# A change to a kernel

A Trainium2 kernel in raw Bass. Each change is traced through the code before it is run; then its result is given, and at the end why.

## The inputs

From the reference program:

~~~python
D_MODEL = 1024
BATCH = 1
SEQ = 256
DEPTH = 2
DEC_BATCH = 8
DEC_SEQ = 8
PAST_LEN = 1024
PAGE_SIZE = 128
H_A = 4
DK_A = 64
DV_A = 128
RET_CHUNK = 128
H_B = 4
DH_B = 64
DIL_PATTERNS = ((128, 1), (512, 4), (2048, 16))
WIN_MAX = 2048
H_C = 4
DQK_C = 32
DV_C = 64
H_X = 4
DH_X = D_MODEL // H_X
N_MEM = 256
D_FF = 2816
N_BUCKETS = 32
MAX_DISTANCE = 128
BLOCK = 128
ROPE_BASE = 10000.0
LN_EPS = 1e-5
RMS_EPS = 1e-6
NEG_INF = -1e30
DEEPNORM_ALPHA = (2 * DEPTH) ** 0.25
DEEPNORM_BETA = (8 * DEPTH) ** -0.25
IN_SPLITS = (H_A * DK_A, H_A * DK_A, H_A * DV_A, H_A * DV_A, H_B * DH_B, H_B * DH_B, H_B * DH_B, H_C * 2 * DQK_C, H_C * 2 * DQK_C, H_C * DV_C)
D_IN = sum(IN_SPLITS)
D_MIX = H_A * DV_A + H_B * DH_B + H_C * DV_C
kernel_name = "hybrid_ret_dilated_diff_step"
~~~

The reference program's inputs, by name, type and shape:

~~~text
x_prompt: float32 [1, 256, 1024]
x_sample: float32 [8, 8, 1024]
mem_prompt: float32 [1, 256, 1024]
cache_diff_k: float32 [80, 2, 128, 4, 64]
cache_diff_v: float32 [80, 2, 128, 4, 64]
cache_win_k: float32 [8, 2, 1024, 4, 64]
cache_win_v: float32 [8, 2, 1024, 4, 64]
state_ret: float32 [8, 2, 4, 64, 128]
cache_mem_k: float32 [8, 2, 256, 4, 256]
cache_mem_v: float32 [8, 2, 256, 4, 256]
page_table: int32 [8, 8]
w_in: float32 [2, 1024, 3072]
w_out: float32 [2, 1024, 1024]
diff_lambda: float32 [2, 4, 32]
diff_subln_g: float32 [2, 64]
rel_bias: float32 [32, 8]
w_xq: float32 [2, 1024, 1024]
w_xk: float32 [2, 1024, 1024]
w_xv: float32 [2, 1024, 1024]
w_xo: float32 [2, 1024, 1024]
ffn1_in: float32 [2, 1024, 5632]
ffn1_out: float32 [2, 2816, 1024]
ffn2_in: float32 [2, 1024, 5632]
ffn2_out: float32 [2, 2816, 1024]
ln_g: float32 [2, 4, 1024]
ln_b: float32 [2, 4, 1024]
~~~

## The kernel

This version passes the check below. Parts that the changes do not touch are left out, as marked.

~~~python
import math
from contextlib import ExitStack
import numpy as np
# ... lines 4 to 9 stand in the diff
AX = mybir.AxisListType
P = 128
D = 1024
KD = D // P
SEQ, DB, DT = 256, 8, 8
NS = DB * DT
T = SEQ + NS
L = 2
PAST, PAGE = 1024, 128
NPG = PAST // PAGE
F = 2816
NF = F // P
HX = 4
NH = 2 * HX
NBUCKET = 32
# ... lines 25 to 27 left out
ALPHA = (2 * L) ** 0.25
LN_EPS, RMS_EPS = 1e-5, 1e-6
NEG = -1e30
LOW = -3.0e38
XSCALE = 256.0 ** -0.5
RING = 4
# ... lines 34 to 39 stand in the diff
ITEMS = MIXER + CROSS
NI = len(ITEMS)
# ... lines 42 to 48 stand in the diff
    def __init__(self, sem, per_layer, first=0):
        self.sem, self.per_layer, self.first = sem, per_layer, first
    def upto(self, layer, n):
        return layer * self.per_layer + (self.first + n)
def view(ap, dims):
    ap = ap[:]
    return bass.AP(ap.tensor, ap.offset, [list(ap.ap[0])] + [list(d) for d in dims])
def build(nc, a, o):
    ctx = ExitStack()
    with ctx:
        def sb(name, shape, dt=F32):
            return ctx.enter_context(nc.sbuf_tensor(name, shape, dt))
        def sem(name):
            return ctx.enter_context(nc.semaphore(name))
# ... lines 63 to 77 stand in the diff
        bias_dd = sb("bias_dd", [P, PAST])
        bias_dn = sb("bias_dn", [P, 4, NS])
        bias_wd = sb("bias_wd", [64, WK])
# ... lines 81 to 89 left out
        gate = sb("gate", [P, 2, T])
        params = sb("params", [P, L, 130])
        cur = sb("cur", [P, 130])
        subg = sb("subg", [P, L, 64])
        curg = sb("curg", [P, 64])
        stat = sb("stat", [P, 2, 16])
        small = sb("small", [P, 64])
        bn = sb("bn", [P, 3, 2, 6])
        mean_var = sb("mean_var", [P, 3, 2])
# ... lines 99 to 104 stand in the diff
        memT = hflat[:, 0:2048].rearrange("p (a b) -> p a b", a=KD)
        mkT = hflat[:, 2048:4096].rearrange("p (a b) -> p a b", a=KD)
        mvt = hflat[:, 4096:6144].rearrange("p (a b) -> p a b", a=2)
# ... lines 108 to 110 left out
        qc = tflat[:, 0:2048].rearrange("p (c b r) -> p c b r", c=KD, b=DB)
# ... lines 112 to 136 left out
        lamv = hflat[:, 6320:6320 + 256].rearrange("p (l v d) -> p l v d", l=L, v=4)
# ... lines 138 to 140 left out
        w_ready = [signal(f"w_ready{i}", 16 * SLOTS // RING) for i in range(RING)]
        w_used = signal("w_used", SLOTS, RING)
        k_ready = [signal(f"k_ready{i}", 16 * (4 * NPG + 8)) for i in range(2)]
        v_ready = [signal(f"v_ready{i}", 16 * (4 * NPG + 8)) for i in range(2)]
        const_in = sem("const_in")
        hank_in = sem("hank_in")
        brow_out = sem("brow_out")
        set_pe, set_act, set_dve = sem("set_pe"), sem("set_act"), sem("set_dve")
        dve_step = signal("dve_step", DVE_STEPS)
        own_set = sem("own_set")
# ... lines 151 to 156 stand in the diff
        tok_psum = signal("tok_psum", 8)
        var_done = signal("var_done", 4)
        sd_done = signal("sd_done", 4)
# ... lines 160 to 163 left out
        x_act = signal("x_act", 16, 1)
        x_dve = signal("x_dve", 16, 1)
        fm_psum = signal("fm_psum", 4)
        fm_done = signal("fm_done", 8)
        tm_psum = signal("tm_psum", 8)
# ... lines 169 to 181 stand in the diff
        rt_dve = signal("rt_dve", 2)
        k_decayed = signal("k_decayed", 1)
# ... lines 184 to 206 left out
        out_st = signal("out_st", 32)
# ... lines 208 to 213 left out
        passed = {e: sem(f"passed_{e}") for e in ("sp", "pe", "dve")}
        def wait_apart(eng, name, awaited, value):
            eng.wait_ge(awaited, value)
            eng.sem_inc(passed[name], 1)
        block = ctx.enter_context(nc.Block())
        CONSTS = [(xT[:], "x"), (decay[:], "decay"), (decay_s[:], "decay_s"), (qdec[:], "qdec"),
# ... lines 220 to 224 left out
        def _(sp):
            for dst, name in CONSTS:
                sp.dma_start(dst, a[name]).then_inc(const_in, 16)
            for dst, name, n in ((lamv, "diff_lambda", L * 128), (subg, "diff_subln_g", L * 64)):
                sp.dma_start(view(dst, [[1, n]]), bass.AP(a[name].tensor, 0, [[0, P], [1, n]])).then_inc(const_in, 16)
# ... lines 230 to 232 left out
            for h in range(NH):
                src = bass.AP(a["brow"].tensor, h * NU + OFF - 255, [[1, P], [1, 256]])
                sp.dma_start(hank[:, h, :], src).then_inc(hank_in, 16)
            for h in range(HX):
                for dst, h0 in ((hank_w, 0), (hank_d, HX)):
                    src = bass.AP(a["brow"].tensor, (h0 + h) * NU, [[1, DT], [1, 1032]])
                    sp.dma_start(dst[DT * h:DT * h + DT, :], src).then_inc(hank_in, 16)
            sp.wait_ge(const_in, 16 * (len(CONSTS) + 2))
            with sp.Fori(0, L) as l:
                def page_numbers(g):
                    return [nc.values_load_multi_w_load_instructions(
                        pt[0:1, bass.ds(g * (2 * NPG) + b2 * NPG, NPG)], [mybir.EngineType.SP],
                        min_val=0, max_val=a["dk"].shape[0] - 1)[1] for b2 in range(2)]
                def pages(numbers, what, ready, slot0):
                    for b2 in range(2):
                        for pg in range(NPG):
# ... lines 249 to 258 stand in the diff
                    for b2 in range(2):
                        src = a[name][bass.ds(l, 1), bass.ds(g * 2 + b2, 1)].rearrange("a b p c -> (a b p) c")
                        sp.dma_start(cache[:, slot0 + b2, 0:n], src).then_inc(ready[b2].sem, 16)
                def win_keys(g):
                    pair("wk", s_psum, 4, g, k_ready, 0, 2 * WK)
                def win_values(g):
                    pair("wv", o_psum, 4, g, v_ready, 2, 2 * WK)
                def cross_keys(g, before):
# ... lines 267 to 276 stand in the diff
                             view(fm[:, 2, 0:1], [[4 * T, 2], [1, 2 * T]])).then_inc(out_prj.sem, 16)
                sp.dma_start(o["tm"][bass.ds(l, 1)].rearrange("a p g c -> (a p) g c"),
                             view(tmat(0, P, 0, 1536, 1), [[2048, 3], [1, 512]])).then_inc(out_prj.sem, 16)
                for g in range(1, 4):
                    numbers.append(page_numbers(g))
                    diff_keys(numbers[g], g)
                    if g > 1:
                        diff_values(numbers[g - 1], g - 1)
                win_keys(0)
                diff_values(numbers[3], 3)
# ... lines 287 to 292 left out
                wait_apart(sp, "sp", st_act.sem, st_act.upto(l, 1))
                sp.dma_start(layer_of(o["s_pro"], l), view(s_pro, [[1, 512]])).then_inc(out_st.sem, 16)
                sp.wait_ge(st_dve.sem, st_dve.upto(l, 4))
                sp.dma_start(layer_of(o["s_dec"], l), view(s_dec, [[1, 2048]])).then_inc(out_st.sem, 16)
# ... lines 297 to 299 left out
                cross_keys(1, len(MIXER))
                with sp.Fori(2, 4) as g:
                    cross_keys(g, len(MIXER))
                    cross_values(g - 1, len(MIXER))
                cross_values(3, len(MIXER))
                sp.wait_ge(mk_act.sem, mk_act.upto(l, 8))
# ... lines 306 to 317 stand in the diff
            with pool.Fori(0, L) as l:
                def load(name, r, at, idx):
                    n = a[name].shape[2]
                    pool.wait_ge(w_used.sem, w_used.upto(l, 1 - RING) + at)
                    pool.dma_start(ring[:, r, 0:n],
                                   a[name][bass.ds(l * (a[name].shape[0] // L) + idx, 1)].rearrange("a p c -> (a p) c")
                                   ).then_inc(w_ready[r].sem, 16)
                pos, index = 0, {"w16": 0, "w11": 0}
                for name, count in SEGMENTS:
                    whole = count // RING * RING
                    with pool.Fori(0, whole // RING) as turn:
                        i = turn * RING
                        for j in range(RING):
                            load(name, (pos + j) % RING, i + (pos + j), i + (index[name] + j))
                    for j in range(whole, count):
                        load(name, (pos + j) % RING, pos + j, index[name] + j)
                    pos += count
                    index[name] += count
        @block.tensor
        def _(pe):
            mm = nc.tensor.matmul
# ... lines 339 to 346 stand in the diff
                last = mm(ps[0:NH, i, 0:w], rel, onehot[:, 512 * i:512 * i + w], start=True, stop=True)
            last.then_inc(set_pe, 1)
            pe.wait_ge(hank_in, 16 * (NH + 2 * HX))
            for h in range(NH):
                last = mm(ps[:, 3 + h // 2, 256 * (h % 2):256 * (h % 2) + 256], selJ, hank[:, h, :],
                          start=True, stop=True)
            last.then_inc(set_pe, 1)
            mm(ps[:, 0, :], sel_d, hank_d[:, 0:512], start=True, stop=True)
            mm(ps[:, 1, :], sel_d, hank_d[:, 512:1024], start=True, stop=True)
            mm(ps[:, 2, 0:DT], sel_d, hank_d[:, 1024:1032], start=True, stop=True).then_inc(set_pe, 1)
            pe.wait_ge(set_dve, 4)
            mm(ps[0:64, 0, 0:256], sel_w, hank_w[:, 0:512].rearrange("p (a c) -> p a c", c=16)[:, :, 0:8],
               start=True, stop=True)
            mm(ps[0:64, 1, :], sel_w, hank_w[:, 512:1024], start=True, stop=True)
            mm(ps[0:64, 2, 0:DT], sel_w, hank_w[:, 1024:1032], start=True, stop=True).then_inc(set_pe, 1)
            pe.wait_ge(set_dve, 5)
            with pe.Fori(0, L) as l:
                def slot(pos, add=0):
                    r = w_ready[pos % RING]
                    pe.wait_ge(r.sem, r.upto(l, 16 * (pos // RING + 1)) + add)
                    return ring[:, pos % RING, :]
# ... lines 368 to 381 stand in the diff
                        i = turn * RING
                        for j in range(RING):
                            chunk(j, i)
                    for j in range(whole, NF):
                        chunk(j, 0)
                    pe.wait_ge(gate_done.sem, gate_done.upto(l, NF * (u + 1)))
                def back_to_tokens(u, m):
                    pe.wait_ge(res_done.sem, res_done.upto(l, 8 * u + m + 1))
                    for g in range(3):
                        w = min(P, T - P * g)
# ... lines 392 to 406 stand in the diff
                    back_to_tokens(u, KD - 1)
                def chunks(pos0, src, n, free, even):
                    for m in range(KD):
                        if m % 2 == 0:
                            w = slot(pos0 + m // 2)
                        free(m)
                        for k in range(KD):
                            last = mm(ps[:, m % 2, 0:n], w[:, ((m % 2) * KD + k) * P:((m % 2) * KD + k + 1) * P],
                                      src[:, k, :], start=(k == 0), stop=(k == KD - 1))
                        last.then_inc((w_used if m % 2 else even).sem, 1)
                        yield m
                def project(u, pos0):
# ... lines 419 to 421 left out
                    for m in chunks(pos0, xT, T, free, out_psum):
                        if m:
                            back_to_tokens(u, m - 1)
                    back_to_tokens(u, KD - 1)
# ... lines 426 to 436 left out
                def projections():
# ... lines 438 to 442 left out
                    for n in range(4):
                        for g in range(3):
# ... lines 445 to 452 left out
                            for k in range(KD):
# ... lines 454 to 458 left out
                                if g == 2 and k % 4 == 3:
                                    last.then_inc(w_used.sem, 1)
                            if g < 2:
                                last.then_inc(tm_psum.sem, 1)
                def memory():
# ... lines 464 to 469 left out
                    for n in range(2):
                        for g in range(2):
# ... lines 472 to 475 left out
                            for k in range(KD):
# ... lines 477 to 481 left out
                                if g == 1 and k % 4 == 3:
                                    last.then_inc(w_used.sem, 1)
# ... lines 484 to 490 left out
                def scores(i, first):
# ... lines 492 to 535 left out
                    last.then_inc(s_psum.sem, 1)
# ... lines 537 to 565 left out
                def values(i, first):
# ... lines 567 to 571 left out
                    if kind in ("diff_dec", "win_dec"):
                        nk, rows, w, col, v0 = (8, 128, 32, 64, 256) if kind == "diff_dec" else (6, 64, 16, 32, 0)
                        cache_in(v_ready, n if kind == "diff_dec" else 4 + n)
                        for hp in range(2):
                            for b2 in range(2):
                                at = w * (2 * hp + b2)
# ... lines 578 to 611 left out
                    last.then_inc(o_psum.sem, 1)
# ... lines 613 to 619 left out
                def retention():
                    pe.wait_ge(o_done.sem, o_done.upto(l, len(MIXER)))
# ... lines 622 to 645 left out
                    for h in range(HX):
# ... lines 647 to 649 left out
                        t, at = aT[h % 2], P * h
# ... lines 651 to 661 left out
                    for h in range(HX):
                        at = P * h
# ... lines 664 to 668 left out
                    for h in range(HX):
                        for g in range(2):
                            last = mm(ps[0:64, 0, P * h:P * h + P], kd[:, g, h, :], tmat(0, P, g, 512 + P * h, P),
                                      start=(g == 0), stop=(g == 1))
                    last.then_inc(st_psum.sem, 1)
                    for g, bank in enumerate((1, 4, 5, 2)):
                        for h in range(HX):
                            last = mm(ps[:, bank, P * h:P * h + P],
                                      view(kx[:, h, 2 * g, 0:1], [[1, P]]), tmat(0, NS, 2, 512 + P * h, P),
# ... lines 678 to 684 left out
                    for i, c in enumerate((0, 1, 2, 3, 6, 7)):
                        if i >= 2:
                            pe.wait_ge(y_act.sem, y_act.upto(l, i - 1))
                        for g in range(3):
                            w = min(P, T - P * g)
                            col = P * min(i, 5)
# ... lines 691 to 699 stand in the diff
                pe.wait_ge(fm_done.sem, fm_done.upto(l, 8))
                pe.wait_ge(tm_act.sem, tm_act.upto(l, 3))
                pe.wait_ge(tm_dve.sem, tm_dve.upto(l, 9))
                pe.wait_ge(q_built.sem, q_built.upto(l, 1))
                attention(0, len(MIXER))
                retention()
                project(1, POS_MIX + 12)
                memory()
                back_to_features(1)
                x_ready(2)
# ... lines 710 to 712 left out
                for _ in chunks(POS_MIX + 24, xT, T, free, qx_psum):
                    pass
                pe.wait_ge(qx_act.sem, qx_act.upto(l, 8))
                attention(len(MIXER), NI)
# ... lines 717 to 725 stand in the diff
            fn = nc.scalar.activation
# ... lines 727 to 745 stand in the diff
                    act.wait_ge(par_done.sem, par_done.upto(l, u + 1))
                    fn(tok[:, 1, :], banks(4, 0, P, 1024), ACT.Identity, bias=lnst[:, 1, 2:3],
# ... lines 748 to 757 stand in the diff
                            act.wait_ge(w_used.sem, w_used.upto(l, POS_MIX + 16 + m // 2 + 1))
                        else:
                            act.wait_ge(mk_psum.sem, mk_psum.upto(l, m // 2 + 1))
                        fn(mkT[:, m, :], ps[:, m % 2, 0:256], ACT.Copy).then_inc(mk_act.sem, 1)
                def exponentials(i):
# ... lines 763 to 769 left out
                    for j, (r0, r1, at, w) in enumerate(parts):
                        cross = kind[:5] == "cross"
                        src = banks(b0, r0, r1, 512)[:, at:at + w] if cross else p[r0:r1, at:at + w]
                        last = fn(p[r0:r1, at:at + w], src, ACT.Exp, bias=st[r0:r1, 4 + j:5 + j],
                                  scale=XSCALE if cross else 1.0, accum_out=st[r0:r1, 8 + j:9 + j])
                    last.then_inc(e_done.sem, 1)
                def copies(i):
                    kind, n = ITEMS[i]
                    t = pT[i % 2]
                    for b in range(BATCHES[i]):
                        act.wait_ge(t_psum.sem, t_psum.upto(l, BEFORE[i] + b + 1))
                        if kind == "diff_dec":
                            last = (fn(t[:, 512 * b:512 * b + 512], ps[:, 6, :], ACT.Copy) if b < 2 else
                                    fn(t[0:NS, 1024:1152], ps[0:NS, 6, 0:P], ACT.Copy))
                        elif kind == "win_dec":
                            fn(t[:, 0:384], ps[:, 6, 0:384], ACT.Copy)
                            last = fn(t[0:NS, 384:448], ps[0:NS, 6, 384:448], ACT.Copy)
                        else:
                            w = {"cross_dec": 128, "cross_pro": 512}.get(kind, 384)
                            last = fn(t[:, 0:w], ps[:, 6, 0:w], ACT.Copy)
                        last.then_inc(t_done.sem, 1)
                def attention(first, end):
                    exponentials(first)
                    for i in range(first, end):
# ... lines 794 to 800 stand in the diff
                        act.wait_ge(w_used.sem, w_used.upto(l, POS_MIX + m // 2 + 1))
                    else:
                        act.wait_ge(fm_psum.sem, fm_psum.upto(l, m // 2 + 1))
                    scale = {0: 64 ** -0.5, 2: 32 ** -0.5}.get(m // 2, 1.0)
                    fn(fm[:, m, :], ps[:, m % 2, 0:T], ACT.Copy, scale=scale).then_inc(fm_done.sem, 1)
                for g in range(3):
                    if g < 2:
                        act.wait_ge(tm_psum.sem, tm_psum.upto(l, 4 + g + 1))
                    else:
                        act.wait_ge(w_used.sem, w_used.upto(l, POS_MIX + 4 + 6))
                    w = min(P, T - P * g)
                    fn(tmat(0, w, g, 1024, 512), ps[0:w, 2 + (6 + g) % 2, :], ACT.Silu).then_inc(tm_act.sem, 1)
                attention(0, len(MIXER))
                for b, dst, scale in ((0, qTp, 1.0), (1, kTp, 0.125)):
                    act.wait_ge(rt_psum.sem, rt_psum.upto(l, b + 1))
                    fn(view(dst, [[1, 512]]), ps[:, b, :], ACT.Copy, scale=scale).then_inc(rt_act.sem, 1)
                for g, bank in ((0, 6), (1, 7), (2, 3)):
                    act.wait_ge(ro_psum.sem, ro_psum.upto(l, 1 if g < 2 else 2))
                    w = min(P, T - P * g)
                    for h in range(HX):
                        last = fn(ytok[0:w, g, P * h:P * h + P], ps[0:w, bank, P * h:P * h + P], ACT.Square,
# ... lines 822 to 824 left out
                fn(view(s_pro, [[1, 512]]), ps[0:64, 0, :], ACT.Copy).then_inc(st_act.sem, 1)
                act.wait_ge(rss_done.sem, rss_done.upto(l, 1))
                fn(small[:, 24:48], small[:, 0:24], ACT.Sqrt).then_inc(rsd_done.sem, 1)
                for i, c in enumerate((0, 1, 2, 3, 6, 7)):
                    act.wait_ge(y_psum.sem, y_psum.upto(l, i + 1))
                    fn(xT[:, c, :], ps[:, i % 2, 0:T], ACT.Copy).then_inc(y_act.sem, 1)
                norm(1, mk_copies)
                act.wait_ge(qc_zero.sem, qc_zero.upto(l, 1))
                for m in range(KD):
                    if m % 2:
                        act.wait_ge(w_used.sem, w_used.upto(l, POS_MIX + 24 + m // 2 + 1))
                    else:
                        act.wait_ge(qx_psum.sem, qx_psum.upto(l, m // 2 + 1))
                    fn(qxT[:, m, :], ps[:, m % 2, 0:SEQ], ACT.Copy)
# ... lines 839 to 846 stand in the diff
            V = nc.vector
            dve.sem_inc(x_dve.sem, 1)
            dve.sem_inc(gate_done.sem, 2)
# ... lines 850 to 860 left out
            dve.wait_ge(const_in, 16 * (len(CONSTS) + 2))
            V.tensor_scalar(yT[:], xT[:], ALPHA, None, ALU.mult)
            dve.wait_ge(set_pe, 1)
            V.tensor_tensor(brow, banks(0, 0, NH, NU), counts, ALU.add).then_inc(set_dve, 1)
            lv = lamv[:, :, :, :]
            own_step(V.tensor_tensor(lamt.rearrange("p (l v d) -> p l v d", l=L, v=2), lv[:, :, 0::2, :], lv[:, :, 1::2, :],
                                     ALU.mult))
            V.tensor_reduce(small[:, 0:4], lamt.rearrange("p (a d) -> p a d", d=32), AX.X, ALU.add).then_inc(set_dve, 1)
# ... lines 869 to 872 left out
            V.tensor_tensor(view(bias_dn[:, 0, 0:1], [[DT, 32], [1, DT]]), view(ps[:, 2, 0:1], [[0, 32], [1, DT]]),
                            view(mask_d[:, 0, 0:1], [[1, 32], [0, DT]]), ALU.add).then_inc(set_dve, 1)
# ... lines 875 to 877 left out
            V.tensor_tensor(view(bias_wn[:, 0, 0:1], [[DT, 32], [1, DT]]), view(ps[0:64, 2, 0:1], [[0, 32], [1, DT]]),
                            view(mask_w[:, 0, 0:1], [[1, 32], [0, DT]]), ALU.add).then_inc(set_dve, 1)
            dve.wait_ge(set_act, 1)
            for i in range(L):
                own_step(V.tensor_tensor(params[:, i, 128:129], small[:, 5 + 2 * i:6 + 2 * i], small[:, 4 + 2 * i:5 + 2 * i],
                                         ALU.subtract))
                own_step(V.tensor_tensor(params[:, i, 128:129], params[:, i, 128:129], lconst[:, i:i + 1], ALU.subtract))
                V.scalar_tensor_tensor(params[:, i, 129:130], lconst[:, 5:6], params[:, i, 128:129], lconst[:, 4:5],
                                       ALU.mult, ALU.add)
                own_step(V.tensor_scalar(subg[:, i, :], subg[:, i, :], lconst[:, 2 + i:3 + i], None, ALU.mult))
            with dve.Fori(0, L) as l:
# ... lines 889 to 895 left out
                        dve.wait_ge(dve_step.sem, dve_step.upto(l, step[0]))
                V.tensor_copy(cur[:], params[:, bass.ds(l, 1), :].rearrange("p a c -> p (a c)"))
# ... lines 898 to 909 stand in the diff
                        for j in range(RING):
                            chunk(j, i)
                    for j in range(whole, NF):
                        chunk(j, 0)
                def statistics(half):
                    for g in range(3):
# ... lines 916 to 926 stand in the diff
                    dve.wait_ge(tok_psum.sem, tok_psum.upto(l, 2 * u + 2))
                    link(statistics(1), alone=True)
                    for g in range(3):
                        w = min(P, T - P * g)
                        last = V.bn_aggr(mean_var[0:w, g, :], bn[0:w, g, :, :].rearrange("p a b -> p (a b)"))
                    link(last)
                    V.tensor_scalar(lnst[:, :, 0], mean_var[:, :, 1], LN_EPS, None, ALU.add).then_inc(var_done.sem, 1)
                    dve.wait_ge(sd_done.sem, sd_done.upto(l, u + 1))
                    link(V.reciprocal(lnst[:, :, 1], lnst[:, :, 1]))
                    V.scalar_tensor_tensor(lnst[:, :, 2], mean_var[:, :, 0], -1.0, lnst[:, :, 1], ALU.mult, ALU.mult)\
                        .then_inc(par_done.sem, 1)
                    for g in (0, 2):
                        w = min(P, T - P * g)
                        last = V.tensor_scalar(tok[0:w, g, :], banks(2 + 2 * g, 0, w, 1024), mean_var[0:w, g, 0:1],
                                               lnst[0:w, g, 1:2], ALU.subtract, ALU.mult)
                    last.then_inc(norm_dve.sem, 1)
                    if fill:
                        fill()
                    for m in range(1, KD, 2):
# ... lines 946 to 956 stand in the diff
                            dve.wait_ge(w_used.sem, w_used.upto(l, pos0 + m // 2 + 1))
                        else:
                            dve.wait_ge(out_psum.sem, out_psum.upto(l, 4 * (u - 1) + m // 2 + 1))
                    return ready
                def token_major(n):
                    for g in range(3):
                        if g < 2:
                            dve.wait_ge(tm_psum.sem, tm_psum.upto(l, 2 * n + g + 1))
                        else:
                            dve.wait_ge(w_used.sem, w_used.upto(l, POS_MIX + 4 + 2 * n + 2))
                        w = min(P, T - P * g)
                        V.tensor_copy(tmat(0, w, g, 512 * n, 512), ps[0:w, 2 + (3 * n + g) % 2, :]).then_inc(tm_dve.sem, 1)
                def rotate():
# ... lines 970 to 972 left out
                    def half(g, i):
                        return view(tmat(0, P, g, 32 * i, 1), [[64, 8], [1, 32]])
                    for g in range(3):
                        for i, (x, t) in enumerate(((0, cos), (1, sin), (0, sin), (1, cos))):
                            last = V.tensor_tensor(rp[i][:, g, :, :], half(g, x), bc(t, g), ALU.mult)
# ... lines 978 to 996 left out
                def maxima(i):
                    kind, n = ITEMS[i]
                    p, st, b0 = prob[i % 2], stat[:, i % 2, :], 3 * (i % 2)
                    if kind[:5] != "cross":
                        wait_apart(dve, "dve", s_psum.sem, s_psum.upto(l, i + 1))
                    else:
                        dve.wait_ge(s_psum.sem, s_psum.upto(l, i + 1))
# ... lines 1004 to 1020 left out
                    else:
# ... lines 1022 to 1024 left out
                        V.tensor_scalar(st[0:r1, 4:4 + k], st[0:r1, 0:k], -XSCALE, None, ALU.mult).then_inc(m_done.sem, 1)
# ... lines 1026 to 1047 left out
                def outputs(i):
                    kind, n = ITEMS[i]
                    dve.wait_ge(o_psum.sem, o_psum.upto(l, i + 1))
# ... lines 1051 to 1082 left out
                def retention():
# ... lines 1084 to 1087 left out
                    V.tensor_tensor(kx[:, :, :, :], view(tmat(0, NS, 2, 256, 1), [[64, HX], [0, DB], [1, 64]]),
                                    view(kmask[:, 0, 0:1], [[DB, HX], [1, DB], [0, 64]]), ALU.mult).then_inc(k_decayed.sem, 1)
# ... lines 1090 to 1094 left out
                    V.tensor_scalar(view(kTs, [[1, 256]]), ps[0:64, 3, 0:256], 0.125, None, ALU.mult).then_inc(rt_dve.sem, 1)
# ... lines 1096 to 1117 left out
                    V.tensor_scalar(small[:, 12:24], small[:, 12:24], 1.0 / P, RMS_EPS, ALU.mult, ALU.add)\
# ... lines 1119 to 1121 left out
                    for g, bank in ((0, 6), (1, 7), (2, 3)):
                        w = min(P, T - P * g)
                        for h in range(HX):
                            V.scalar_tensor_tensor(ytok[0:w, g, P * h:P * h + P], ps[0:w, bank, P * h:P * h + P],
                                                   small[0:w, 36 + 4 * g + h:37 + 4 * g + h],
                                                   tmat(0, w, g, 1024 + P * h, P), ALU.mult, ALU.mult)
                    heads = view(ytok[:, 0, 512:513], [[768, 3], [64, HX], [1, 64]])
                    link(V.tensor_tensor(heads, heads, view(small[:, 24:25], [[HX, 3], [1, HX], [0, 64]]), ALU.mult))
                    V.tensor_tensor(heads, heads, view(curg[:, 0:1], [[0, 3], [0, HX], [1, 64]]), ALU.mult)\
                        .then_inc(y_done.sem, 1)
                def mv_copies():
                    for n in range(2):
                        for g in range(2):
                            if g == 0:
                                dve.wait_ge(mv_psum.sem, mv_psum.upto(l, n + 1))
# ... lines 1137 to 1144 stand in the diff
                token_major(3)
                spread_queries()
                attention(0, len(MIXER))
                retention()
# ... lines 1149 to 1158 stand in the diff
    c = {}
    c["ident"] = np.eye(P, dtype=f)
    c["selJ"] = np.eye(P, dtype=f)[::-1].copy()
# ... lines 1162 to 1171 left out
    half = NBUCKET // 2
    large = half + (np.log(np.maximum(n, 1).astype(f) / half) / math.log(128 / half) * half).astype(np.int32)
    bucket = np.where(n < half, n, np.minimum(large, NBUCKET - 1))
# ... lines 1175 to 1194 left out
    part = np.arange(P) // 64
    pair = np.arange(4)
# ... lines 1197 to 1203 left out
    pos = np.zeros((3, P), f)
    pos[0], pos[1] = np.arange(P), P + np.arange(P)
# ... lines 1206 to 1287 left out
~~~

## The check

Each version is built for the chip and then run in the instruction-level simulator with its race detector on. The run must end, and the outputs must be finite and agree with the reference within bounds. A version can fail by a data race, a semaphore race, a deadlock, NaN or inf, wrong values, a read of memory that it has not written, or a refusal by the build. The simulator fills memory that was never written with NaN and refuses most reads of bytes that still belong to an earlier tile. The race detector takes semaphore waits and drains, with what follows from them, as order. Queue order serves between TensorE's matmuls and transposes, except in the row-tile case below; on another engine it does not order a compute instruction's write after an earlier compute instruction's read, whatever the distance. It also counts as data races, when nothing orders them, two engines on one PSUM bank and 32-partition quadrant, reads included; two matmuls from different row tiles of one tiling mode into one bank and quadrant; and two Pool instructions in which different Q7 cores both read or both write the same 16 partitions, the cores being counted from each operand's start partition. A wait on an engine's compute instruction covers its earlier compute instructions. Most reads of SBUF or PSUM bytes last written under another tensor's name are refused, padding included.

## Change 1, to the kernel above

~~~diff
--- before.py
+++ after.py
@@ -4,6 +4,7 @@
 import concourse.bass as bass
 from concourse import mybir
 F32 = mybir.dt.float32
+F32R = mybir.dt.float32r
 I32 = mybir.dt.int32
 ALU = mybir.AluOpType
 ACT = mybir.ActivationFunctionType
@@ -34,6 +35,7 @@
 SEGMENTS = [("w16", 22), ("w11", 16), ("w16", 32), ("w16", 22), ("w11", 16)]
 SLOTS = sum(n for _, n in SEGMENTS)
 POS_FFN1, POS_MIX, POS_FFN2 = 0, 38, 70
+FFN_SLOTS = NF + 2 * KD
 assert SLOTS % RING == 0
 MIXER = [(k, i) for k in ("diff_dec", "win_dec", "win_pro", "diff_pro") for i in range(4)]
 CROSS = [(k, i) for k in ("cross_dec", "cross_pro") for i in range(4)]
@@ -42,7 +44,6 @@
 BATCHES = [3 if k == "diff_dec" else 1 for k, _ in ITEMS]
 BEFORE = [sum(BATCHES[:i]) for i in range(NI)]
 NB = sum(BATCHES)
-LEAD = 1 + NI - (len(MIXER) + 4)
 DVE_STEPS = 79
 CHUNK_DECAY = [float(np.float32(np.exp(DT * np.log1p(-2.0 ** (-5.0 - h))))) for h in range(HX)]
 class Signal:
@@ -63,15 +64,20 @@
         def signal(name, per_layer, first=0):
             return Signal(sem(name), per_layer, first)
         ring = sb("ring", [P, RING, 2048])
+        cache_at = nc.sbuf_base
         cache = sb("cache", [P, 4, 2048])
+        xT_at = nc.sbuf_base
         xT = sb("xT", [P, KD, T])
         yT = sb("yT", [P, KD, T])
         tok = sb("tok", [P, 3, 1024])
+        hid_at = nc.sbuf_base
         hid = sb("hid", [P, NF, T])
+        fm_at = nc.sbuf_base
         fm = sb("fm", [P, 8, T])
         arena = sb("arena", [P, 4480])
         qd = sb("qd", [P, 2, DB, 64])
         qw = sb("qw", [P, 2, DB, 32])
+        s_dec_at = nc.sbuf_base
         s_dec = sb("s_dec", [P, 4, HX, P])
         s_pro = sb("s_pro", [64, HX, P])
         bias_pro = sb("bias_pro", [P, NH, 256])
@@ -99,6 +105,14 @@
         lnst = sb("lnst", [P, 3, 3])
         pt = sb("pt", [1, DB * NPG], I32)
         ps = ctx.enter_context(nc.psum_tensor("ps", [P, 8, 512], F32))
+        def part(name, shape, at):
+            return nc.alloc_sbuf_tensor_at(name, shape, F32R, offset=at)
+        w_high = part("w_high", [P, 2, 2048], cache_at)
+        w_low = part("w_low", [P, 2, 2048], cache_at + 2 * 2048 * 4)
+        x_high = part("x_high", [P, KD, T], s_dec_at)
+        x_low = part("x_low", [P, KD, T], xT_at)
+        h_high = part("h_high", [P, NF, T], hid_at)
+        h_low = part("h_low", [P, NF, T], fm_at)
         hflat = hid[:, :, :].rearrange("p a b -> p (a b)")
         def tmat(r0, r1, g, c, n):
             return hflat[r0:r1, 2048 * g + c:2048 * g + c + n]
@@ -151,6 +165,12 @@
         cur_done = signal("cur_done", 1)
         a_psum = signal("a_psum", 2 * NF)
         silu_done = signal("silu_done", 2 * NF)
+        hi_w = signal("hi_w", 2 * FFN_SLOTS)
+        lo_w = signal("lo_w", 2 * FFN_SLOTS)
+        hi_x = signal("hi_x", 8, 4)
+        lo_x = signal("lo_x", 8)
+        prod_done = signal("prod_done", 2 * NF)
+        hi_h = signal("hi_h", 2 * NF)
         gate_done = signal("gate_done", 2 * NF, 2)
         out_psum = signal("out_psum", 8)
         res_done = signal("res_done", 32)
@@ -169,13 +189,13 @@
         tm_act = signal("tm_act", 3)
         tm_dve = signal("tm_dve", 9)
         q_built = signal("q_built", 1)
-        s_psum = signal("s_psum", NI, LEAD)
+        s_psum = signal("s_psum", NI)
         m_done = signal("m_done", NI)
         e_done = signal("e_done", NI)
         p_done = signal("p_done", NI)
         t_psum = signal("t_psum", NB)
         t_done = signal("t_done", NB)
-        o_psum = signal("o_psum", NI, LEAD)
+        o_psum = signal("o_psum", NI)
         o_done = signal("o_done", NI)
         rt_psum = signal("rt_psum", 4)
         rt_act = signal("rt_act", 2)
@@ -249,10 +269,12 @@
                             src = a[what][bass.ds(numbers[b2][pg], 1), bass.ds(l, 1)].rearrange("a b p c -> (a b p) c")
                             sp.dma_start(cache[:, slot0 + b2, 256 * pg:256 * pg + 256], src).then_inc(ready[b2].sem, 16)
                 def diff_keys(numbers, before):
-                    wait_apart(sp, "sp", s_psum.sem, s_psum.upto(l, before))
+                    if before:
+                        wait_apart(sp, "sp", s_psum.sem, s_psum.upto(l, before))
                     pages(numbers, "dk", k_ready, 0)
                 def diff_values(numbers, before):
-                    wait_apart(sp, "sp", o_psum.sem, o_psum.upto(l, before))
+                    if before:
+                        wait_apart(sp, "sp", o_psum.sem, o_psum.upto(l, before))
                     pages(numbers, "dv", v_ready, 2)
                 def pair(name, used, before, g, ready, slot0, n):
                     sp.wait_ge(used.sem, used.upto(l, before) + g)
@@ -267,10 +289,11 @@
                     pair("ck", s_psum, before, g, k_ready, 0, 2048)
                 def cross_values(g, before):
                     pair("cv", o_psum, before, g, v_ready, 2, 2048)
+                numbers = [page_numbers(0)]
+                wait_apart(sp, "sp", w_used.sem, w_used.upto(l, POS_FFN1 + FFN_SLOTS))
+                diff_keys(numbers[0], 0)
+                diff_values(numbers[0], 0)
                 sp.dma_start(view(s_dec, [[1, 2048]]), layer_of(a["state"], l)).then_inc(st_in.sem, 16)
-                numbers = [page_numbers(0)]
-                diff_keys(numbers[0], len(MIXER) + 4 - NI)
-                diff_values(numbers[0], len(MIXER) + 4 - NI)
                 sp.wait_ge(fm_done.sem, fm_done.upto(l, 8))
                 sp.wait_ge(tm_dve.sem, tm_dve.upto(l, 9))
                 sp.dma_start(o["fm"][bass.ds(l, 1)].rearrange("a p c t -> (a p) c t"),
@@ -306,12 +329,12 @@
                 sp.dma_start(layer_of(o["mk"], l), view(mkT, [[1, 2048]])).then_inc(out_mem.sem, 16)
                 sp.wait_ge(mv_dve.sem, mv_dve.upto(l, 4))
                 sp.dma_start(layer_of(o["mv"], l), view(mvt, [[1, 2048]])).then_inc(out_mem.sem, 16)
-                wait_apart(sp, "sp", out_st.sem, out_st.upto(l, 32))
             sp.wait_ge(x_act.sem, x_act.upto(L - 1, 16))
             sp.wait_ge(x_dve.sem, x_dve.upto(L - 1, 16))
             sp.dma_start(o["x"], xT[:]).then_inc(out_x, 16)
             sp.wait_ge(out_prj.sem, out_prj.upto(L - 1, 32))
             sp.wait_ge(out_mem.sem, out_mem.upto(L - 1, 32))
+            sp.wait_ge(out_st.sem, out_st.upto(L - 1, 32))
             sp.wait_ge(out_x, 16)
         @block.gpsimd
         def _(pool):
@@ -339,8 +362,6 @@
             def tr(out, in_):
                 return nc.tensor.transpose(out, in_, ident[0:in_.shape[0], 0:in_.shape[0]])
             pe.sem_inc(w_used.sem, RING)
-            pe.sem_inc(s_psum.sem, LEAD)
-            pe.sem_inc(o_psum.sem, LEAD)
             pe.wait_ge(const_in, 16 * (len(CONSTS) + 2))
             for i in range(3):
                 w = min(512, NU - 512 * i)
@@ -368,14 +389,20 @@
                 def x_ready(u):
                     pe.wait_ge(x_dve.sem, x_dve.upto(l, 4 * u))
                     wait_apart(pe, "pe", x_act.sem, x_act.upto(l, 4 * u))
-                def ffn_in(u, pos0):
+                def split_product(out, r, tile, high, low, first, last):
+                    w = slice(tile * P, (tile + 1) * P)
+                    mm(out, w_high[:, r, w], high, start=first, stop=False)
+                    mm(out, w_high[:, r, w], low, start=False, stop=False)
+                    return mm(out, w_low[:, r, w], high, start=False, stop=last)
+                def ffn_in(u):
+                    wait_apart(pe, "pe", lo_x.sem, lo_x.upto(l, 4 * (u + 1)))
                     def chunk(j, i):
-                        w = slot(pos0 + j, 4 * i)
+                        pe.wait_ge(lo_w.sem, lo_w.upto(l, FFN_SLOTS * u + j + 1) + i)
                         pe.wait_ge(gate_done.sem, gate_done.upto(l, NF * u + j - 1) + i)
                         for half, done in ((0, a_psum), (1, w_used)):
                             for k in range(KD):
-                                last = mm(ps[:, 2 * (j % 2) + half, 0:T], w[:, (half * KD + k) * P:(half * KD + k + 1) * P],
-                                          xT[:, k, :], start=(k == 0), stop=(k == KD - 1))
+                                last = split_product(ps[:, 2 * (j % 2) + half, 0:T], j % 2, half * KD + k,
+                                                     x_high[:, k, :], x_low[:, k, :], k == 0, k == KD - 1)
                             last.then_inc(done.sem, 1)
                     whole = NF // RING * RING
                     with pe.Fori(0, whole // RING) as turn:
@@ -392,15 +419,16 @@
                         last = tr(ps[0:w, 2 + 2 * g + m // 4, P * (m % 4):P * (m % 4) + P], yT[:, m, P * g:P * g + w])
                     if m % 4 == 3:
                         last.then_inc(tok_psum.sem, 1)
-                def project_ffn(u, pos0):
+                def project_ffn(u, f):
                     for m in range(KD):
                         if m >= 2:
                             pe.wait_ge(res_done.sem, res_done.upto(l, 8 * u + m - 1))
                         for half in range(2):
-                            w = slot(pos0 + 2 * m + half)
+                            pe.wait_ge(lo_w.sem, lo_w.upto(l, FFN_SLOTS * f + NF + 2 * m + half + 1))
                             for k in range(11):
-                                last = mm(ps[:, m % 2, 0:T], w[:, k * P:(k + 1) * P], hid[:, 11 * half + k, :],
-                                          start=(half == 0 and k == 0), stop=(half == 1 and k == 10))
+                                last = split_product(ps[:, m % 2, 0:T], half, k, h_high[:, 11 * half + k, :],
+                                                     h_low[:, 11 * half + k, :], half == 0 and k == 0,
+                                                     half == 1 and k == 10)
                             last.then_inc(w_used.sem, 1)
                         if m:
                             back_to_tokens(u, m - 1)
@@ -691,9 +719,8 @@
                             last = tr(ps[:, i % 2, P * g:P * g + w], ytok[0:w, g, col:col + P])
                         last.then_inc(y_psum.sem, 1)
                     pe.wait_ge(y_act.sem, y_act.upto(l, 6))
-                x_ready(0)
-                ffn_in(0, POS_FFN1)
-                project_ffn(0, POS_FFN1 + NF)
+                ffn_in(0)
+                project_ffn(0, 0)
                 back_to_features(0)
                 x_ready(1)
                 projections()
@@ -717,9 +744,8 @@
                 pe.wait_ge(o_done.sem, o_done.upto(l, NI))
                 project(2, POS_MIX + 28)
                 back_to_features(2)
-                x_ready(3)
-                ffn_in(1, POS_FFN2)
-                project_ffn(3, POS_FFN2 + NF)
+                ffn_in(1)
+                project_ffn(3, 1)
                 back_to_features(3)
         @block.scalar
         def _(act):
@@ -727,19 +753,39 @@
             act.sem_inc(x_act.sem, 1)
             act.wait_ge(set_dve, 2)
             fn(small[:, 4:8], small[:, 0:4], ACT.Exp).then_inc(set_act, 1)
+            act.wait_ge(const_in, 16 * (len(CONSTS) + 2))
+            fn(x_high[:], xT[:], ACT.Copy).then_inc(hi_x.sem, 4)
             with act.Fori(0, L) as l:
+                def high_weights(f, s, add=0):
+                    pos = (POS_FFN1, POS_FFN2)[f] + s
+                    n = 2048 if s < NF else 11 * P
+                    r = w_ready[pos % RING]
+                    act.wait_ge(r.sem, r.upto(l, 16 * (pos // RING + 1)) + 4 * add)
+                    if s >= 2:
+                        act.wait_ge(w_used.sem, w_used.upto(l, pos - 1) + add)
+                    fn(w_high[:, pos % 2, 0:n], ring[:, pos % RING, 0:n], ACT.Copy).then_inc(hi_w.sem, 1)
+                high_weights(0, 0)
+                high_weights(0, 1)
                 act.wait_ge(cur_done.sem, cur_done.upto(l, 1))
-                def ffn_gate(u, pos0):
-                    def chunk(j, i, c):
+                def ffn_gate(u):
+                    def chunk(j, i):
                         act.wait_ge(a_psum.sem, a_psum.upto(l, NF * u + j + 1) + i)
                         fn(gate[:, j % 2, :], ps[:, 2 * (j % 2), 0:T], ACT.Silu).then_inc(silu_done.sem, 1)
+                        high_weights(u, j + 2, i)
                     whole = NF // RING * RING
                     with act.Fori(0, whole // RING) as turn:
                         i = turn * RING
                         for j in range(RING):
-                            chunk(j, i, i + j)
+                            chunk(j, i)
                     for j in range(whole, NF):
-                        chunk(j, 0, j)
+                        chunk(j, 0)
+                    for s in range(NF + 2, FFN_SLOTS):
+                        high_weights(u, s)
+                def high_x(u, pair):
+                    act.wait_ge(x_act.sem, x_act.upto(l, 4 * u + pair + 1))
+                    act.wait_ge(x_dve.sem, x_dve.upto(l, 4 * u + pair + 1))
+                    c = slice(2 * pair, 2 * pair + 2)
+                    fn(x_high[:, c, :], xT[:, c, :], ACT.Copy).then_inc(hi_x.sem, 1)
                 def norm(u, fill=None):
                     act.wait_ge(var_done.sem, var_done.upto(l, u + 1))
                     fn(lnst[:, :, 1], lnst[:, :, 0], ACT.Sqrt).then_inc(sd_done.sem, 1)
@@ -748,10 +794,16 @@
                        scale=lnst[:, 1, 1:2]).then_inc(norm_act.sem, 1)
                     if fill:
                         fill()
+                    if u == 2:
+                        act.wait_ge(out_st.sem, out_st.upto(l, 32))
                     for m in range(0, KD, 2):
                         act.wait_ge(xt_psum.sem, xt_psum.upto(l, 8 * u + m + 1))
                         fn(xT[:, m, :], ps[:, 0, 0:T], ACT.Identity, bias=cur[:, 64 + 8 * u + m:65 + 8 * u + m], scale=cur[:, 8 * u + m:8 * u + m + 1]
                            ).then_inc(x_act.sem, 1)
+                        if u >= 2 and m:
+                            high_x(u, m // 2 - 1)
+                    if u >= 2:
+                        high_x(u, 3)
                 def mk_copies():
                     for m in range(KD):
                         if m % 2:
@@ -794,7 +846,7 @@
                         copies(i)
                         if i + 1 < end:
                             exponentials(i + 1)
-                ffn_gate(0, POS_FFN1)
+                ffn_gate(0)
                 norm(0)
                 for m in range(8):
                     if m % 2:
@@ -839,8 +891,10 @@
                     fn(qc[:, m, :, DT * (m // 2):DT * (m // 2) + DT],
                        ps[:, m % 2, SEQ:T].rearrange("p (b t) -> p b t", b=DB), ACT.Copy).then_inc(qx_act.sem, 1)
                 attention(len(MIXER), NI)
+                high_weights(1, 0)
+                high_weights(1, 1)
                 norm(2)
-                ffn_gate(1, POS_FFN2)
+                ffn_gate(1)
                 norm(3)
         @block.vector
         def _(dve):
@@ -898,12 +952,29 @@
                 V.tensor_copy(curg[:], subg[:, bass.ds(l, 1), :].rearrange("p a c -> p (a c)")).then_inc(cur_done.sem, 1)
                 wait_apart(dve, "dve", cur_done.sem, cur_done.upto(l, 1))
                 neglam, sign = cur[:, 128:129], cur[:, 129:130]
+                def low_weights(f, s, add=0):
+                    pos = (POS_FFN1, POS_FFN2)[f] + s
+                    n = 2048 if s < NF else 11 * P
+                    dve.wait_ge(hi_w.sem, hi_w.upto(l, FFN_SLOTS * f + s + 1) + add)
+                    V.tensor_tensor(w_low[:, pos % 2, 0:n], ring[:, pos % RING, 0:n],
+                                    w_high[:, pos % 2, 0:n].bitcast(F32), ALU.subtract).then_inc(lo_w.sem, 1)
+                def low_x(f, pair):
+                    dve.wait_ge(hi_x.sem, hi_x.upto(l, 4 * (f - 1) + pair + 1))
+                    c = slice(2 * pair, 2 * pair + 2)
+                    V.tensor_tensor(x_low[:, c, :], xT[:, c, :], x_high[:, c, :].bitcast(F32), ALU.subtract)\
+                        .then_inc(lo_x.sem, 1)
                 def ffn_gate(u, pos0):
                     def chunk(j, i):
                         dve.wait_ge(silu_done.sem, silu_done.upto(l, NF * u + j + 1) + i)
                         dve.wait_ge(w_used.sem, w_used.upto(l, pos0 + j + 1) + i)
-                        V.tensor_tensor(hid[:, bass.ds(i + j, 1), :], gate[:, j % 2:j % 2 + 1, :],
-                                        ps[:, 2 * (j % 2) + 1:2 * (j % 2) + 2, 0:T], ALU.mult).then_inc(gate_done.sem, 1)
+                        h, c = gate[:, j % 2:j % 2 + 1, :], bass.ds(i + j, 1)
+                        V.tensor_tensor(h, h, ps[:, 2 * (j % 2) + 1:2 * (j % 2) + 2, 0:T], ALU.mult).then_inc(prod_done.sem, 1)
+                        dve.wait_ge(prod_done.sem, prod_done.upto(l, NF * u + j + 1) + i)
+                        V.tensor_copy(h_high[:, c, :], h).then_inc(hi_h.sem, 1)
+                        dve.wait_ge(hi_h.sem, hi_h.upto(l, NF * u + j + 1) + i)
+                        V.tensor_tensor(h_low[:, c, :], h, h_high[:, c, :].bitcast(F32), ALU.subtract)\
+                            .then_inc(gate_done.sem, 1)
+                        low_weights(u, j + 2, i)
                     whole = NF // RING * RING
                     with dve.Fori(0, whole // RING) as turn:
                         i = turn * RING
@@ -916,11 +987,13 @@
                         w = min(P, T - P * g)
                         last = V.bn_stats(bn[0:w, g, half, :], ps[0:w, 2 + 2 * g + half, :])
                     return last
-                def norm(u, scale, ready, fill=None):
+                def norm(u, scale, ready, fill=None, after=None):
                     for m in range(KD):
                         ready(m)
                         V.scalar_tensor_tensor(yT[:, m, :], ps[:, m % 2, 0:T], scale, yT[:, m, :], ALU.mult, ALU.add)\
                             .then_inc(res_done.sem, 1)
+                        if after:
+                            after(m)
                         if m == 6:
                             dve.wait_ge(tok_psum.sem, tok_psum.upto(l, 2 * u + 1))
                             statistics(0)
@@ -946,11 +1019,25 @@
                         dve.wait_ge(xt_psum.sem, xt_psum.upto(l, 8 * u + m + 1))
                         V.tensor_scalar(xT[:, m, :], ps[:, 1, 0:T], cur[:, 8 * u + m:8 * u + m + 1],
                                         cur[:, 64 + 8 * u + m:65 + 8 * u + m], ALU.mult, ALU.add).then_inc(x_dve.sem, 1)
-                    dve.wait_ge(x_dve.sem, x_dve.upto(l, 4 * u + 4))
-                    dve.wait_ge(x_act.sem, x_act.upto(l, 4 * u + 4))
-                    V.tensor_scalar(yT[:], xT[:], ALPHA, None, ALU.mult)
-                def ffn_out(pos0):
-                    return lambda m: dve.wait_ge(w_used.sem, w_used.upto(l, pos0 + NF + 2 * m + 2))
+                        if m > 1:
+                            residual(u, m // 2 - 1)
+                    residual(u, 3)
+                def residual(u, pair):
+                    dve.wait_ge(x_dve.sem, x_dve.upto(l, 4 * u + pair + 1))
+                    dve.wait_ge(x_act.sem, x_act.upto(l, 4 * u + pair + 1))
+                    c = slice(2 * pair, 2 * pair + 2)
+                    V.tensor_scalar(yT[:, c, :], xT[:, c, :], ALPHA, None, ALU.mult)
+                    if u == 2:
+                        low_x(1, pair)
+                def ffn_out(f):
+                    def ready(m):
+                        if m < KD - 1:
+                            low_weights(f, NF + 2 * m + 2)
+                        dve.wait_ge(w_used.sem, w_used.upto(l, (POS_FFN1, POS_FFN2)[f] + NF + 2 * m + 2))
+                    def after(m):
+                        if m < KD - 1:
+                            low_weights(f, NF + 2 * m + 3)
+                    return ready, after
                 def square_out(u, pos0):
                     def ready(m):
                         if m % 2:
@@ -1137,8 +1224,14 @@
                             else:
                                 dve.wait_ge(w_used.sem, w_used.upto(l, POS_MIX + 20 + 2 * n + 2))
                             V.tensor_copy(mvt[:, g, 512 * n:512 * n + 512], ps[:, g, :]).then_inc(mv_dve.sem, 1)
+                for pair in range(4):
+                    low_x(0, pair)
+                low_weights(0, 0)
+                low_weights(0, 1)
                 ffn_gate(0, POS_FFN1)
-                norm(0, 0.5, ffn_out(POS_FFN1))
+                ready, after = ffn_out(0)
+                norm(0, 0.5, ready, after=after)
+                V.memset(tmat(64, P, 2, 0, 2048), 0.0)
                 token_major(0)
                 rotate()
                 token_major(1)
@@ -1149,10 +1242,11 @@
                 norm(1, 1.0, square_out(1, POS_MIX + 12), mv_copies)
                 V.memset(view(tok[:, 0, 0:1], [[1, 2048]]), 0.0).then_inc(qc_zero.sem, 1)
                 attention(len(MIXER), NI)
-                norm(2, 1.0, square_out(2, POS_MIX + 28))
+                norm(2, 1.0, square_out(2, POS_MIX + 28), after=lambda m: low_weights(1, m - 4) if m in (4, 5) else None)
                 wait_apart(dve, "dve", out_mem.sem, out_mem.upto(l, 32))
                 ffn_gate(1, POS_FFN2)
-                norm(3, 0.5, ffn_out(POS_FFN2))
+                ready, after = ffn_out(1)
+                norm(3, 0.5, ready, after=after)
                 assert step[0] == DVE_STEPS, step[0]
 def constants():
     f = np.float32
~~~

### Trace

**Step 1. The diff, hunk by hunk.**
- Imports and constants: `F32R` and `FFN_SLOTS = NF + 2 * KD` = 22 + 16 = 38 are added, and `LEAD` goes.
- SBUF: addresses are captured before `cache`, `xT`, `hid`, `fm` and `s_dec`. `w_high`/`w_low` lie over `cache`, `x_high` over `s_dec` and onward, `x_low` over `xT`, `h_high` over `hid`, and `h_low` over `fm` and onward.
- Semaphores: `hi_w`, `lo_w`, `hi_x` (first 4), `lo_x`, `prod_done` and `hi_h` are new. `s_psum` and `o_psum` lose their lead.
- SP: the first cache loads and the `s_dec` load move behind `w_used.upto(l, 38)`. The per-layer `out_st` wait moves to the end of the kernel.
- PE: FFN matmuls become three products from the high and low parts, waiting on `lo_x` and `lo_w`.
- ACT: rounds weights into `w_high` and x into `x_high`, and waits on `out_st` in `norm(2)`.
- DVE: subtracts into `w_low`, `x_low` and `h_low`. `yT` scaling is split by pairs in `residual`, `tmat(64, P, 2, ...)` is zeroed, and `low_weights` calls are threaded through.

**Step 2. Do the overlays stay inside their hosts?** `w_high` is 2·2048·4 = 16384 bytes and `w_low` begins 16384 bytes later, so both fill `cache` exactly. `x_high` is 8·320·4 = 10240 bytes; `s_dec` has 8192 and `s_pro` 2048, total 10240. `h_high` equals `hid`. `h_low` is 22·320·4 = 28160 bytes; `fm` 10240 plus `arena` 17920 gives 28160. `x_low` equals `xT`. The sizes match if allocation is contiguous.

**Step 3. Weight slots, first, middle and last.** For j = 0, i = 0, ACT makes slot 2 after `w_used.upto(l, pos - 1)` = 4 + 1, so slot 0 is consumed; parity 0 is free. In turn 2 (i = 8), j = 3, s = 5 with add 8 means slot 13: the wait is 4 + 4 + 8 = 16, slot 11 consumed. `4 * add` = 32 on `w_ready` is two rounds of 16, correct. For j = 21, s = 23 has n = 1408, an out-projection width. `lo_w` follows `hi_w`, and PE's `lo_w` target matches the slot number. `POS_FFN2` is 70, even, so PE's `j % 2` agrees with `pos % 2`. The ring slot is freed by PE's `w_used`, after both ring readers. These counts hold.

**Step 4. Can the two weight preparations in `norm(2)` hang?** Slot 70 is loaded once slot 66 is used, and slot 71 once slot 67 is used; `project(2, POS_MIX + 28)` uses those at m = 1 and m = 3. ACT's `high_weights(1, 0)` and `(1, 1)` precede its `norm(2)`. DVE asks for them only at m = 4 and 5, after serving m = 0 to 4. Of ACT and DVE, PE needs only DVE's `res_done` to get there, so there is no cycle.

**Step 5. The hidden chunk.** `V.tensor_tensor(h, h, ...)` increments `prod_done`, DVE waits for it, `tensor_copy` increments `hi_h`, DVE waits again, then `h_low` is written and `gate_done` rises. Each same-engine read after a write has a wait. ACT rewrites `gate[:, j % 2]` after `a_psum` for j, and PE started j after `gate_done.upto(l, NF * u + j - 1)`, whose value demands chunk j − 2. Closed by that line.

**Step 6. `s_dec` against `x_high`.** In layer 0 the state DMA follows `w_used` at 38 slots, so PE's FFN1 reads are complete, and DVE's reads came before PE's through `lo_x`. Before overwriting for FFN2, ACT has `act.wait_ge(out_st.sem, out_st.upto(l, 32))`, value 32: both stores have landed. The store itself waits on `st_dve`, so this holds.

**Step 7. `hi_x` values.** The setup increment of 4 meets `low_x(0, pair)` in layer 0: 4 + 4·(−1) + pair + 1 = 1 to 4. `norm(2)` adds 5 to 8, which `low_x(1, pair)` awaits; `norm(3)` adds 9 to 12, which layer 1's `low_x(0, pair)` awaits as 8 + 1 to 8 + 4. The counts agree.

**Step 8. `x_low` replaces `xT` in place: have all earlier readers of `xT` finished?** The readers since its last write are ACT's copies into `x_high` (at setup or in `high_x`) and DVE's scaling into `yT`. For FFN1, the scaling is followed on DVE by `wait_apart(dve, "dve", cur_done.sem, ...)` on a later DVE instruction; a wait covers earlier ones, so `low_x(0, ...)` is ordered in both layers.

For FFN2, take `norm(2)` at m = 3, which calls `residual(2, 0)`. The order of instructions is:
- waits for `x_dve` ≥ 4·2 + 1 and `x_act` ≥ the same (each plus its lead);
- `V.tensor_scalar(yT[:, c, :], xT[:, c, :], ALPHA, None, ALU.mult)`, c = 0:2, with no increment;
- `low_x(1, 0)`: `dve.wait_ge(hi_x.sem, ...)` for value 5;
- `V.tensor_tensor(x_low[:, c, :], xT[:, c, :], ...)`, writing the very bytes of `xT[:, 0:2, :]`.

Does `hi_x` = 5 imply that the scaling finished? ACT raises it in `high_x(2, 0)`, after `x_act` and `x_dve` reach pair 0. Those are increments of the normalisations that wrote `xT`, all issued before the scaling. `x_dve` for m = 3 is also issued before it, so no wait on it covers the scaling. The next DVE increment after the scaling is `lo_x`, carried by the writer itself.

**Step 9. Does anything else order that pair?** Both are DVE instructions, so only queue order remains. The check says queue order on an engine other than TensorE does not order a write after an earlier read. The DVE page in the Trainium skill likewise warns that the pipeline flush after each DVE instruction is a start-to-start gap and not a visibility fence. The same gap recurs for pairs 1, 2 and 3: at m = 5 and 7 and in the closing `residual(u, 3)`. The wait at m = 5 is on `xt_psum` from PE, which depends on earlier normalisations and not on the scaling.

**Step 10. Remaining places.** The `yT` results of `residual(2, ...)` are read in `norm(3)` after many `prod_done` waits, which cover them. The memset of `tmat(64, P, 2, 0, 2048)` comes after `w_used` for the last FFN1 slot, so PE has left `h_high`, and it renews bytes of the padding rows. `w_low` over the value slots is written after DVE's `outputs` waits on `o_psum`. Which parts of `arena` are read later is in lines left out, so nothing rests on them. A matmul with both operands `F32R` and F32 PSUM output breaks no printed rule.

**Step 11. Weighing.** Steps 3 to 7 show counts that meet and no cycle, so the run should get through FFN1 and the mixer. The unordered pair in layer 0's `norm(2)` is present on every schedule: a DVE read of `xT[:, 0:2, :]` and a DVE write of `x_low[:, 0:2, :]` on the same addresses, with no wait covering the read. Values would probably come out right in order, but the race detector should report it first. The forecast is a data race.

Verdict before the run: it fails with a data race (chance of passing: 12 in 100).

### Result

The version passed the check.

## Why change 1 passed

A near version read memory that it had not written, or went out of bounds:

~~~text
RuntimeError: Attempt to read data for sbuf tensor hid (id: 11) accessed memory that's potentially conflicting with
  - h_high_53 (line 109, 
~~~

From that version to this one:

~~~diff
--- before.py
+++ after.py
@@ -1232,4 +1232,5 @@
                 ready, after = ffn_out(0)
                 norm(0, 0.5, ready, after=after)
+                V.memset(tmat(64, P, 2, 0, 2048), 0.0)
                 token_major(0)
                 rotate()
~~~

The place that could most easily have broken is the padding of token group 2. T is 320, so `w = min(P, T - P * g)` leaves 64 rows there and `token_major` writes only those. Yet `rotate` reads `tmat(0, P, g, 32 * i, 1)` for g = 2, and the `o["tm"]` DMA reads three groups on all partitions.

In the passing kernel `ffn_gate` wrote `hid[:, bass.ds(i + j, 1), :]` itself, on all 128 partitions, so rows 64 to 127 were last written under the name `hid`. The change writes `h_high` over the same bytes. The check's stated rule then decides: most reads of bytes last written under another tensor's name are refused, padding included.

`V.memset(tmat(64, P, 2, 0, 2048), 0.0)` rewrites rows 64 to 127, columns 4096 to 6143 of `hflat`, under `hid`. It follows the last `w_used` wait of `norm(0)`, which covers PE's reads of `h_high`. The near version lacks only that line, and its message names `hid` conflicting with `h_high`. The reader is not named; `rotate` is likely the first.

The run also reported no race between `residual` and `low_x`. No printed wait explains that.

On a chip. No chip run of this version is shown, and a pass in the simulator leaves that open.

The trace in hindsight. Step 11's forecast went wrong. Step 9 applied the check's queue-order sentence to `V.tensor_scalar(yT[:, c, :], xT[:, c, :], ...)` followed by the write of `x_low`, and from it step 11 called the unordered pair present on every schedule and forecast a data race. The run reported none, although no printed wait covers that earlier read; the reason is not shown.

Step 9 also leaned on the Trainium skill's VectorE page beyond its words. Its measured hazard is a read after a write. It reports no measurement of the opposite order, and it adds that a next instruction which is not held starts before the pipeline empties. So the page neither shows nor rules out harm from a write after a read, and the step should have kept the two directions apart.

Step 10 met the deciding memset and placed it rightly after `w_used`, but of its purpose it said only that it "renews bytes". It did not name the readers, `tmat(0, P, g, 32 * i, 1)` and the `o["tm"]` view, or the check's rule on names. Comparing `ps[0:w, ...]` in `token_major` with those full-height reads would have shown why the line is needed.

To carry over. When a buffer's writes move to an alias over the same bytes, list every full-partition read under the old name, padding rows included, and find the write under that name which comes after the alias. A measured read-after-write hazard on VectorE is not by itself evidence for a write-after-read one.
